# A change to a kernel

A Trainium2 kernel in Tile. Each change is traced through the code before it is run; then its result is given, and at the end why.

## The inputs

From the reference program:

~~~python
D_MODEL = 2048
BATCH = 1
SEQ = 512
DEPTH = 1
CHUNK = 64
MEM_TOKENS = 256
NORM_EPS = 1e-6
GDN_HEAD_DIM = 128
GDN_WIDTH = D_MODEL // 2
GDN_HEADS = GDN_WIDTH // GDN_HEAD_DIM
GDN_CONV = 4
GDN_COLS = 4 * GDN_WIDTH + 2 * GDN_HEADS
RWKV_HEAD_DIM = 64
RWKV_WIDTH = D_MODEL - GDN_WIDTH
RWKV_HEADS = RWKV_WIDTH // RWKV_HEAD_DIM
RWKV_DECAY_RANK = 64
RWKV_AAA_RANK = 64
RWKV_GATE_RANK = 160
RWKV_GN_EPS = 64e-5
RWKV_COLS = 3 * RWKV_WIDTH + RWKV_DECAY_RANK + RWKV_AAA_RANK + RWKV_GATE_RANK
IN_PROJ_COLS = GDN_COLS + RWKV_COLS
XA_HEADS = 4
XA_HEAD_DIM = D_MODEL // XA_HEADS
D_FF = 4 * D_MODEL
kernel_name = "hybrid_gdn_rwkv7_xattn_block"
~~~

The reference program's inputs, by name, type and shape:

~~~text
x: float32 [1, 512, 2048]
mem: float32 [1, 256, 2048]
norm_mix: float32 [1, 2048]
w_in: float32 [1, 2048, 7472]
gdn_conv_w: float32 [1, 4, 3072]
gdn_A_log: float32 [1, 8]
gdn_dt_bias: float32 [1, 8]
gdn_norm_w: float32 [1, 128]
rwkv_mu: float32 [1, 3360]
rwkv_w0: float32 [1, 1024]
rwkv_w2: float32 [1, 64, 1024]
rwkv_a0: float32 [1, 1024]
rwkv_a2: float32 [1, 64, 1024]
rwkv_g2: float32 [1, 160, 1024]
rwkv_k_k: float32 [1, 1024]
rwkv_k_a: float32 [1, 1024]
rwkv_r_k: float32 [1, 16, 64]
rwkv_ln_w: float32 [1, 1024]
rwkv_ln_b: float32 [1, 1024]
w_out: float32 [1, 2048, 2048]
norm_xattn: float32 [1, 2048]
norm_mem: float32 [1, 2048]
xattn_wq: float32 [1, 2048, 2048]
xattn_wk: float32 [1, 2048, 2048]
xattn_wv: float32 [1, 2048, 2048]
xattn_wo: float32 [1, 2048, 2048]
norm_mlp: float32 [1, 2048]
mlp_w_up: float32 [1, 2048, 8192]
mlp_w_down: float32 [1, 8192, 2048]
norm_final: float32 [2048]
~~~

## The kernel

This version passes the check below. Parts that the changes do not touch are left out, as marked.

~~~python
import math
from contextlib import ExitStack
import numpy as np
import concourse.bass as bass
import concourse.tile as tile
from concourse import mybir
F32 = mybir.dt.float32
F32R = mybir.dt.float32r
AF = mybir.ActivationFunctionType
ALU = mybir.AluOpType
AX = mybir.AxisListType
PSUM = bass.MemoryType.PSUM
DRAM = bass.MemoryType.DRAM
P = 128
T = 512
M = 256
KD = 16
GH = 8
NIN = 59
C = math.exp(-0.5)
CST = {}
# ... lines 22 to 28 stand in the diff
PRM = {}
_off = 0
for _n, _w in (("norm_mix", 16), ("norm_xattn", 16), ("norm_mem", 16), ("norm_mlp", 16),
               ("norm_final", 16), ("mu", 27), ("w0", 8), ("a0", 8), ("kk", 8), ("ka", 8),
               ("rk", 8), ("lnw", 8), ("lnb", 8), ("conv", 96), ("gnw", 1), ("dtb", 1),
# ... lines 34 to 37 left out
def constants():
    c = np.zeros((P, NCST), np.float32)
    def put(name, a):
        o, w = CST[name]
        c[:, o:o + w] = a
    i = np.arange(P)
    put("ident", np.eye(P))
    put("ones", 1.0)
    j = np.arange(64)
    st = (j[:, None] < j[None, :]).astype(np.float32)
    inc = (j[:, None] <= j[None, :]).astype(np.float32)
    put("mA", np.tile(np.concatenate([st, inc], 1), (2, 1)))
    def level(n, s):
        a = np.arange(n)
        blk = a[:, None] // (2 * s) == a[None, :] // (2 * s)
        return (blk & (a[:, None] % (2 * s) >= s) & (a[None, :] % (2 * s) < s)).astype(np.float32)
    put("lv64", np.concatenate([np.tile(level(64, 16 << l), (2, 1)) for l in range(2)], 1))
# ... lines 55 to 61 stand in the diff
    V, S, GP, PE = nc.vector, nc.scalar, nc.gpsimd, nc.tensor
    es = ExitStack()
    pc = es.enter_context(tc.tile_pool(name="pc", bufs=1))
    pd = es.enter_context(tc.tile_pool(name="pd", bufs=1, space=DRAM))
    ps = es.enter_context(tc.tile_pool(name="ps", bufs=1, space=PSUM))
    pw = es.enter_context(tc.tile_pool(name="pw", bufs=1))
    pa = es.enter_context(tc.tile_pool(name="pa", bufs=1))
    pq_cm = tc.tile_pool(name="pq", bufs=1)
    pq = pq_cm.__enter__()
    prm = pc.tile([P, NPRM], F32, name="prm")
    nc.sync.dma_start(prm, I["prm"])
    NC0 = 256
    cst0 = pc.tile([P, NC0], F32, name="cst0")
    cst = pq.tile([P, NCST - NC0], F32, name="cst")
    def K(name):
        o, w = CST[name]
        return cst0[:, o:o + w] if o < NC0 else cst[:, o - NC0:o - NC0 + w]
    def col(name, i=0):
        o, w = PRM[name]
        return prm[:, o + i:o + i + 1]
    def cols(name):
# ... lines 83 to 96 stand in the diff
        PE.matmul(o, l, r, start=start, stop=stop)
    def rsq(o, x, scale, eps):
        S.activation(o, x, AF.Ln, bias=eps, scale=scale)
        S.activation(o, o, AF.Exp, scale=-0.5)
    def split(src, hi, lo, gain=None):
        if gain is None:
            S.copy(hi, src)
            V.tensor_tensor(out=lo, in0=src, in1=hi.bitcast(F32), op=ALU.subtract)
        else:
            S.activation(hi, src, AF.Copy, scale=gain)
            V.scalar_tensor_tensor(out=lo, in0=src, scalar=gain, in1=hi.bitcast(F32),
# ... lines 108 to 110 left out
    def wraw():
        wcnt[0] += 1
        return tile_of(pw, [P, 1024], F32, "wraw", f"wraw{wcnt[0]}", NWR)
    def wsplit():
        scnt[0] += 1
        return (tile_of(pw, [P, 1024], F32R, "whi", f"whi_{scnt[0]}", NWS),
                tile_of(pw, [P, 1024], F32R, "wlo", f"wlo_{scnt[0]}", NWS))
    def wload(src):
        raw = wraw()
        nc.sync.dma_start(raw if len(src.shape) == 2 else raw.rearrange("p (a b) -> p a b", b=P), src)
# ... lines 121 to 123 left out
    def gemm(pt, wsrc, nk, hi, lo):
        for h in range(nk // 8):
            wh, wl = wload(wsrc[:, h * 1024:(h + 1) * 1024] if nk > 8 else wsrc)
            for kk in range(8):
                k = h * 8 + kk
                sl = slice(kk * P, (kk + 1) * P)
# ... lines 130 to 132 left out
    clock = dict.fromkeys(("PE", "DVE", "ACT", "POOL", "SP"), 0.0)
    landed, seen, slot, holder, turns = {}, {}, {}, {}, {}
    state = {"table": "", "dma": 0.0, "shape": None}
    CROSS = 150.0
    def tile_of(pool, shape, dt, tag, nm, bufs):
        t = pool.tile(shape, dt, tag=tag, name=nm, bufs=bufs)
        turns[tag] = turns.get(tag, -1) + 1
        slot[t.tensor.name] = (tag, turns[tag] % bufs)
        holder[tag, turns[tag] % bufs] = t.tensor.name
        return t
# ... lines 143 to 147 left out
    class Lane:
        def __init__(self, eng, key, wait=0.0, margin=0.0):
            self.eng, self.key, self.slack = eng, key, (wait, margin)
        def __getattr__(self, nm):
            def op(*a, **k):
                aps = [x for x in list(a) + [k[n] for n in sorted(k) if n != "out"] if isinstance(x, bass.AP)]
                out = k["out"] if "out" in k else aps.pop(0)
                return self.key, nm, getattr(self.eng, nm), a, k, out, aps, self.slack
            return op
    SL, SM = Lane(nc.sync, "SP", wait=6000.0), Lane(nc.sync, "SP", margin=2500.0)
    DV, AC, GS, TE, SY = (Lane(e, k) for e, k in ((V, "DVE"), (S, "ACT"), (GP, "POOL"), (PE, "PE"), (nc.sync, "SP")))
    def cost(op):
        eng, nm, _, a, k, out, ins, _ = op
        n = out.free_size()
# ... lines 162 to 174 stand in the diff
                return 60 + 0.3 * n
            if nm == "tensor_scalar":
                return 210 + 0.45 * n
            if nm == "tensor_tensor_scan":
                return 90 + 2.2 * n
            return 190 + 1.05 * n if nm == "scalar_tensor_tensor" else 154 + 1.05 * n
        if eng == "ACT":
            need = {AF.Tanh: "e", AF.Ln: "l", AF.Exp: "e"}.get(a[2] if len(a) > 2 else None)
            return (140 + 0.885 * n + 80 * sum(isinstance(x, bass.AP) for x in k.values())
                    + (40 if len(a) > 2 else 0) + (1283 if need and need != state["table"] else 0))
        if eng == "POOL":
            return 116 + 0.75 * n if nm == "memset" else 235 + 2.3 * n
        return 100.0
    def start(op):
        eng, out = op[0], where(op[5])
        t = clock[eng]
        for b, log in [(where(i), landed) for i in op[6]] + [(out, landed), (out, seen)]:
            x, by = log.get(b, (0.0, eng))
            if eng == "SP" and by == "DMA" and b == out and log is landed:
                continue
            t = max(t, x + op[7][0] + (0.0 if by == eng else CROSS))
        return t
    def issue(op):
        eng, nm, f, a, k, out, ins, slack = op
        t = start(op)
        d = cost(op)
        f(*a, **k)
        if eng == "SP":
            clock[eng] = t + (620 if any(x.tensor.name[:2] in ("bg", "nd") for x in [out] + ins) else 330)
            size = math.prod(out.shape) * 4
            state["dma"] = max(state["dma"], t + 330) + size / 300
            t, eng = max(state["dma"] + 700, t + 2900) + slack[1], "DMA"
        else:
            t += d
            clock[eng] = t
        if eng == "PE":
            state["shape"] = None if ins[0].dtype == F32R else (ins[0].partition_size(), ins[0].free_size())
        if eng == "ACT" and len(a) > 2 and a[2] in (AF.Tanh, AF.Ln, AF.Exp):
            state["table"] = "l" if a[2] == AF.Ln else "e"
        landed[where(out)] = (t, eng)
        for i in ins:
            b = where(i)
            if seen.get(b, (0.0, 0))[0] < t:
                seen[b] = (t, eng)
    events = set()
    chains = []
    def chain(gen, rank, done=None):
        chains.append([gen, rank, done, None, None])
    def after(*ev):
        return lambda: ev in events
    def run():
        while chains:
            best = None
            for c in list(chains):
                while c[3] is None:
                    if c[4] is not None:
# ... lines 231 to 235 left out
                    except StopIteration:
                        chains.remove(c)
                        if c[2] is not None:
                            events.add(c[2])
# ... lines 240 to 244 left out
                if c[3] is None:
# ... lines 246 to 248 left out
                if best is None or key < best[0]:
# ... lines 250 to 257 left out
        yield AC.activation(o, x, AF.Ln, bias=eps, scale=scale)
# ... lines 259 to 262 left out
    def split_(src, hi, lo, gain=None):
        if gain is None:
            yield AC.copy(hi, src)
            yield DV.tensor_tensor(out=lo, in0=src, in1=hi.bitcast(F32), op=ALU.subtract)
        else:
            yield AC.activation(hi, src, AF.Copy, scale=gain)
            yield DV.scalar_tensor_tensor(out=lo, in0=src, scalar=gain, in1=hi.bitcast(F32),
                                          op0=ALU.mult, op1=ALU.subtract)
    lock = []
# ... lines 272 to 274 left out
        hi, lo = (tile_of(pm, [P, 512], F32R, t, f"{t}_{pt.tensor.name}", 1) for t in ("sumh", "suml"))
        yield from split_(sq, hi, lo)
        yield TE.matmul(pt, which, lo, start=True, stop=False)
        yield TE.matmul(pt, which, hi, start=False, stop=True)
        lock.pop()
    def act_tile(nm, dt=F32R):
# ... lines 281 to 285 left out
    pm_cm = tc.tile_pool(name="pm", bufs=1)
    pm = pm_cm.__enter__()
    cnt = [0]
    def tl(tag, w=512, bufs=1, shape=None):
        cnt[0] += 1
        return tile_of(pm, shape or [P, w], F32, tag, f"{tag}_{cnt[0]}", bufs)
# ... lines 292 to 311 left out
    def rawload(i):
# ... lines 313 to 315 left out
        o = raws[i] if len(wq[i][1].shape) == 2 else raws[i].rearrange("p (a b) -> p a b", b=M)
        return SY.dma_start(o, wq[i][1])
    def loader():
        w = nm = 0
        for i, (kind, _) in enumerate(wq):
            yield lambda: i in raws
            if kind == "w":
                if w in (2, 3):
                    hi, lo = (tile_of(pm, [P, 1024], F32R, t, f"w{t}", 1) for t in ("BK", "AR", "GA", "GB")[2 * w - 4:2 * w - 2])
# ... lines 325 to 329 left out
                if w in piece:
                    yield after("piece", w)
                    yield from split_(raws[i][:, 512:], hi[:, 512:], lo[:, 512:])
                else:
                    yield from split_(raws[i], hi, lo)
# ... lines 335 to 337 left out
            else:
                yield from (memory if kind == "m" else squares)(nm % 4, raws[i])
                nm += 1
# ... lines 341 to 344 left out
    def consts():
        yield lambda: len(xr) == KD
        yield SY.dma_start(cst0, I["cst"][:, 0:NC0])
        yield SY.dma_start(cst, I["cst"][:, NC0:])
        events.add(("consts",))
    def late(i):
        yield lambda: len(xr) == KD and i - 1 in raws
        yield rawload(i)
    def pieces():
        for i in piece:
            halves[i] = hi, lo = wsplit()
            yield from split_(piece[i], hi[:, 0:512], lo[:, 0:512])
            events.add(("piece", i))
    def half(i):
        return lambda: i in halves and (i not in piece or ("piece", i) in events)
    xhi, xlo = [], []
    acc = tl("r")
# ... lines 362 to 368 stand in the diff
            hi, lo = act_tile(f"xhi{k}"), act_tile(f"xlo{k}")
            yield from split_(xr[k], hi, lo, col("norm_mix", k))
            xhi.append(hi)
            xlo.append(lo)
            if k + XA < KD:
                yield xload(k + XA)
    def xsum():
        yield AC.activation(rstd[:, 0:1], b_one, AF.Ln)
        for k in range(KD):
            yield lambda: len(xhi) > k
            if k == 0:
                yield AC.activation(acc, xr[k], AF.Square)
            else:
                sq = short()
                yield AC.activation(sq, xr[k], AF.Square)
                yield DV.tensor_tensor(out=acc, in0=acc, in1=sq, op=ALU.add)
        yield after("consts")
        pt = psb("pss", "scr", 1)
        yield TE.matmul(pt, ones, acc, start=True, stop=True)
        yield from rsq_(rstd, pt, 1.0 / 2048, b_eps6)
    dp = pq.tile([P, 28], F32, name="dp")
    omu, nA = dp[:, 0:27], dp[:, 27:28]
    hw0, ha0, hka, hgnw, hconv = (cols(n) for n in ("w0", "a0", "ka", "gnw", "conv"))
    onesr = pq.tile([P, P], F32R, name="onesr")
    bonesr = pq.tile([P, P], F32R, name="bonesr")
    def derived():
        yield DV.tensor_scalar(out=omu, in0=cols("mu"), scalar1=-1.0, scalar2=1.0, op0=ALU.mult, op1=ALU.add)
        for t in (hw0, ha0, hka, hgnw, hconv):
            yield DV.tensor_scalar(out=t, in0=t, scalar1=0.5, scalar2=None, op0=ALU.mult)
        yield after("consts")
        yield DV.tensor_copy(onesr, ones)
        yield DV.memset(bonesr.bitcast(F32), 0.0)
        for h in (slice(0, 64), slice(64, 128)):
            yield DV.tensor_copy(bonesr[h, h], ones[h, h])
    ybuf = [pm.tile([P, 515], F32, name=f"y{i}") for i in range(NY)]
    yfree = list(range(NY))
    ys = {}
    def evict(n, pt):
        yield after("rstd")
        yield lambda: bool(yfree)
        b = yfree.pop(0)
        yield DV.tensor_tensor(out=ybuf[b][:, 3:515], in0=pt, in1=rstd, op=ALU.mult)
        ys[n] = b
        events.add(("py", n))
# ... lines 413 to 433 left out
    def projections():
# ... lines 435 to 453 left out
        for i, (n, h) in enumerate(kpo):
# ... lines 455 to 470 left out
            khl.append(t)
            chain(kevict(n, pt, t[:, 0:M], t[:, M:2 * M]), 0)
        for i in range(2 * KD):
            n, g = i // 2, i % 2
            yield after("kp", KD - 2 + i) if i < 2 else after("kq", i - 2)
# ... lines 476 to 478 left out
            for hh, pt in enumerate(pts):
                for d in range(4):
                    k = g * 8 + hh * 4 + d
                    sl = slice((hh * 4 + d) * P, (hh * 4 + d + 1) * P)
                    ab = [TE.matmul(pt, wh[:, sl], khl[k], start=d == 0, stop=d == 3),
                          TE.matmul(pt[:, 0:M], wl[:, sl], khl[k][:, 0:M], start=False, stop=False)]
# ... lines 485 to 487 left out
    def kevict(n, pt, hi, lo):
        if n == 0:
            yield after("mrs")
        else:
            yield after("kp", n - 1)
        u, t, mw = rstd[:, M:2 * M], ybuf[macc[0]][:, 0:M], ybuf[macc[0]][:, M:2 * M]
        yield AC.copy(u, pt[:, M:2 * M])
        yield DV.tensor_tensor(out=t, in0=pt[:, 0:M], in1=u, op=ALU.add)
        yield DV.tensor_tensor(out=t, in0=t, in1=mw, op=ALU.mult)
        yield from split_(t, hi, lo)
        events.add(("kp", n))
        if n == KD - 1:
            yield after("mrs", 1)
            yfree.append(macc[0])
    def qevict(i, pts):
        yield lambda: bool(yfree)
        b = yfree.pop(0)
        for hh, pt in enumerate(pts):
            o = ybuf[b][:, hh * M:(hh + 1) * M]
            yield AC.copy(o, pt[:, 0:M])
            yield DV.tensor_tensor(out=o, in0=o, in1=pt[:, M:2 * M], op=ALU.add)
        events.add(("kq", i))
        yield SY.dma_start(KQd[i // 2][:, i % 2 * 512:i % 2 * 512 + 512], ybuf[b][:, 0:512])
        yfree.append(b)
    def shiftmix(n, mi, o):
        yield after("py", n)
        y = ybuf[ys[n]]
        yield AC.activation(o, y[:, 2:514], AF.Copy, scale=col("mu", mi))
# ... lines 516 to 523 stand in the diff
        R = tl("gE")
        yield DV.memset(R, 0.0)
        rs128 = tl("bon")
        g8 = slice(32, 40)
        b8 = slice(64, 72)
        yield after("rstd")
        yield AC.activation(nA, col("alog"), AF.Exp)
        yield DV.tensor_scalar(out=nA, in0=nA, scalar1=-1.0, scalar2=None, op0=ALU.mult)
        yield DV.memset(rs128[g8, :], 1.0)
# ... lines 533 to 540 stand in the diff
        yield DV.tensor_scalar(out=sg1, in0=sg1, scalar1=0.5, scalar2=0.5, op0=ALU.mult, op1=ALU.add)
        yield from split_(sg1, sgh, sgl)
        events.add(("lowrank",))
        yield from shiftmix(2, 2, y2)
        yield AC.activation(y2[0:32, :], y2[0:32, :], AF.Tanh, scale=0.5)
        yield AC.activation(R[b8, :], y2[b8, :], AF.Tanh, scale=0.5)
        yield DV.tensor_scalar(out=y2[0:32, :], in0=y2[0:32, :], scalar1=0.5, scalar2=0.5,
                               op0=ALU.mult, op1=ALU.add)
        yield AC.copy(sst[0:32, :], y2[0:32, :])
        yield AC.copy(sst[64:96, :], y2[0:32, :])
        yield DV.tensor_tensor(out=y2[0:32, :], in0=y2[0:32, :], in1=sst[0:32, :].bitcast(F32), op=ALU.subtract)
        yield AC.copy(sst[32:64, :], y2[0:32, :])
        x_, e_ = short(t="st"), tl("gkn")
        yield DV.tensor_scalar(out=x_[g8, :], in0=y2[g8, :], scalar1=col("dtb")[g8, :], scalar2=None, op0=ALU.add)
        yield DV.scalar_tensor_tensor(out=e_[g8, :], in0=x_[g8, :], scalar=-1.0, in1=x_[g8, :],
                                      op0=ALU.mult, op1=ALU.min)
        yield AC.activation(e_[g8, :], e_[g8, :], AF.Exp)
        yield AC.activation(e_[g8, :], e_[g8, :], AF.Ln, bias=b_one[g8, :])
        yield DV.scalar_tensor_tensor(out=x_[g8, :], in0=x_[g8, :], scalar=0.0, in1=e_[g8, :],
                                      op0=ALU.max, op1=ALU.add)
        yield DV.tensor_scalar(out=x_[g8, :], in0=x_[g8, :], scalar1=nA[g8, :], scalar2=None, op0=ALU.mult)
        yield DV.tensor_tensor_scan(out=R[g8, :], data0=rs128[g8, :], data1=x_[g8, :], initial=0.0,
                                    op0=ALU.mult, op1=ALU.add)
        R3 = R.rearrange("p (c t) -> p c t", t=P)
        tail = tl("gqn")
        t3 = tail.rearrange("p (c t) -> p c t", t=P)
        yield DV.tensor_tensor(out=t3[g8], in0=R3[g8, :, P - 1:P].broadcast_to([8, 4, P]),
                               in1=R3[g8], op=ALU.subtract)
        yield AC.activation(R[96:104, :], tail[g8, :], AF.Exp)
        yield DV.tensor_scalar(out=R[b8, :], in0=R[b8, :], scalar1=0.5, scalar2=0.5, op0=ALU.mult, op1=ALU.add)
        pt = psb("prt", "scg", 1)
        for c in range(4):
            yield TE.transpose(pt[:, c * P:(c + 1) * P], R[:, c * P:(c + 1) * P], ident)
        yield SY.dma_start(Rd, R[32:96, :])
        yield DV.tensor_copy(RT, pt.rearrange("p (c a b) -> p c a b", a=4, b=32)[:, :, 1:4, 0:8])
    hA, hB = HALF = slice(0, 64), slice(64, 128)
    solving = []
    TAU = [0] * 4 + [1] * 4
    def pairs(*lists):
        for i in range(0, max(map(len, lists)), 2):
            for l in lists:
                yield from l[i:i + 2]
    WTz = pq.tile([P, 7, P], F32, name="WTz")
    BTz = pq.tile([P, 7, P], F32, name="BTz")
    TtG = pq.tile([P, 4, P], F32, name="TtG")
# ... lines 586 to 604 left out
    def inverse_blocks(nm, store, m, tags, temps, ready, out, moved=False):
# ... lines 606 to 630 left out
        for t, dst in (("T", Tm), ("U", Tt)):
            full = views(bg[m, t])[0]
            n = m // 2
            for z in (0, 1):
                if t == "T" or not moved:
                    yield SM.dma_start(dst[HALF[z]], full[:, z * n:z * n + n, :])
                else:
                    for c in (0, n // 2):
                        yield SM.dma_start(dst[HALF[z ^ (c > 0)], c:c + n // 2, :],
                                           full[:, z * n + c:z * n + c + n // 2, :])
        out += [Tm, Tt]
    def inverse_levels(nm, Tm, Tt, N3, tags, big):
# ... lines 643 to 645 left out
        def prod(a, b, out, l, r):
            return TE.matmul(out[HALF[b]], l[HALF[a]], r[HALF[a]], start=True, stop=True)
        for l in range(2):
            mk = K("lv64")[:, l * 64:(l + 1) * 64].unsqueeze(1).broadcast_to([P, 2, 64])
            xt = tl(tags[0])
            X = v(xt)
            px = [psb(f"{nm}x{l}", "mg"), psb(f"{nm}w{l}", "mg")]
            pr = lambda c, r: prod(r, r ^ c // 2, col64(px[c // 2], c % 2), N3[:, c, r * 64:r * 64 + 64], Tm[:, c, :])
            yield from pairs([pr(*x) for x in L], [pr(*x) for x in H])
            for f in (0, 1):
                yield DV.tensor_tensor(out=X[:, f * 2:f * 2 + 2], in0=v(px[f])[:, 0:2], in1=mk, op=ALU.mult)
            A, B = psb(f"{nm}u{l}", "mg"), psb(f"{nm}t{l}", "mg")
            tx = lambda c, a, b, o, n: prod(a, b, col64(o, n), Tt[:, c, :], X[:, c, :])
            xt_ = lambda c, a, b, o, n: prod(a, b, col64(o, n), X[:, c, :], Tt[:, c, :])
            if l == 0:
                yield from pairs([tx(c, r, r, A, 4 + c) for c, r in L] + [xt_(c, r, r, A, c) for c, r in L + H],
# ... lines 662 to 665 left out
                for a, b, x in ((hA, hB, 64), (hB, hA, 0)):
                    yield AC.copy(big[b, 2:4, x:x + 64], Tt[a, 2:4])
        yield from pairs([p for c in (0, 1) for p in (tx(c, 0, 0, A, c), xt_(c, 1, 1, A, c))],
                         [p for c in (2, 3) for p in (tx(c, 1, 0, B, c - 2), xt_(c, 0, 1, B, c - 2))])
        for f, pt in ((0, A), (2, B)):
            yield DV.tensor_tensor(out=Tm[hA, f:f + 2], in0=Tm[hA, f:f + 2], in1=v(pt)[hA, 0:2], op=ALU.add)
        for f, pt, x in ((0, A, Tt[hB, 0:2]), (2, B, big[hB, 2:4, 64:128])):
            yield DV.tensor_tensor(out=big[hB, f:f + 2, 64:128], in0=x, in1=v(pt)[hB, 0:2], op=ALU.add)
        ys_ = [prod(0, 1, col64(B, 4 + c), N3[:, c, 64:128], Tm[:, c, :]) for c in range(4)]
        us = [xt_(c, c // 2, 0, (A, B)[c // 2], 2 + c % 2) for c in (0, 2, 1, 3)]
        for p in zip(us, ys_):
            yield from p
        Y = xt[:, 256:512]
        yield DV.tensor_copy(Y[hB], B[hB, 256:512])
        for f, pt, x in ((0, A, Tt[hA, 0:2]), (2, B, big[hA, 2:4, 0:64])):
            yield DV.tensor_tensor(out=big[hA, f:f + 2, 0:64], in0=x, in1=v(pt)[hA, 2:4], op=ALU.add)
        for c in range(4):
            yield TE.matmul(col64(A, 4 + c)[hA], Y[hB, c * 64:(c + 1) * 64], big[hB, c, 64:128], start=True, stop=True)
        yield DV.tensor_copy(big[hA, :, 64:128], v(A[:, 256:512])[hA])
# ... lines 685 to 705 stand in the diff
        E2 = tl("E2")
        yield AC.activation(E2, Lg, AF.Exp, scale=-1.0)
        k_ = tl("k")
        yield from shiftmix(base + 1, 4 + 3 * j, k_)
        sq = short()
        yield AC.activation(sq, k_, AF.Square, scale=col("kk", j))
        pn = psb(f"pn{j}")
        yield from sums_(pn, bonesr, sq)
        kp = tl("kp")
# ... lines 715 to 720 stand in the diff
        yield from shiftmix(base, 3 + 3 * j, r_)
        v_ = tl("v")
# ... lines 723 to 729 stand in the diff
        yield DV.scalar_tensor_tensor(out=kE, in0=kk, scalar=0.5, in1=E2, op0=ALU.mult, op1=ALU.mult)
        AR = tl("AR", shape=[P, 8, 2, 64])
        yield DV.scalar_tensor_tensor(out=AR[:, :, 0, :], in0=c3(kk), scalar=-1.0, in1=E1[:, :, 0:64],
                                      op0=ALU.mult, op1=ALU.mult)
        yield DV.tensor_tensor(out=AR[:, :, 1, :], in0=c3(r_), in1=E1[:, :, 1:65], op=ALU.mult)
        for h, a, b in ((hA, 0, 1), (hB, 1, 0)):
            yield DV.scalar_tensor_tensor(out=BK[h, :, a, :], in0=c3(tA)[h], scalar=1.0, in1=c3(kE)[h],
                                          op0=ALU.add, op1=ALU.mult)
            yield DV.tensor_tensor(out=BK[h, :, b, :], in0=c3(kp)[h], in1=c3(E2)[h], op=ALU.mult)
        flat = lambda a: a.rearrange("p a b -> p (a b)")
        G = [tl(f"G{nm}", shape=[P, 8, P]) for nm in "AB"]
        GA, GB = G
        for q in range(2):
            pgs = [psb(f"pg{nm}{j}_{q}") for nm in "AB"]
            for c in range(4):
                for pg, h in zip(pgs[::-1], (hB, hA)):
                    yield TE.matmul(pg[:, c * P:(c + 1) * P], flat(BK[h, q * 4 + c]), flat(AR[h, q * 4 + c]),
                                    start=True, stop=True)
            for pg, g in zip(pgs, G):
                yield DV.tensor_tensor(out=g[:, q * 4:q * 4 + 4, :], in0=pg.rearrange("p (c t) -> p c t", t=P),
                                       in1=K("mA").unsqueeze(1).broadcast_to([P, 4, P]), op=ALU.mult)
        def store(full):
            yield SY.dma_start(full[:, 0:8, :], GA[hA, :, 0:64])
            yield SY.dma_start(full[:, 8:16, :], GB[hB, :, 0:64])
        inv = []
        chain(inverse_blocks(f"ri{j}", store, 16, ("k", "r", "E2"), lambda: (short(), short(240)), lambda: True, inv,
                             True), 1, ("ri", j))
        yield DV.scalar_tensor_tensor(out=kp, in0=r_, scalar=col("rk", j), in1=kp, op0=ALU.mult, op1=ALU.mult)
        pb = psb(f"pb{j}")
        yield from sums_(pb, bonesr, kp)
        if j:
            yield after("end", j - 1)
        bon = tl("bon")
        yield DV.tensor_tensor(out=bon, in0=pb, in1=v_, op=ALU.mult)
        events.add(("bon", j))
        CS = [slice(c * 64, (c + 1) * 64) for c in range(8)]
        L4, H4 = [(h, c) for c in range(4) for h in (0, 1)], [(h, c) for c in range(4, 8) for h in (0, 1)]
        def prod(a, b, out, l, r):
            return TE.matmul(out[HALF[b]], l[HALF[a]], r[HALF[a]], start=True, stop=True)
        Kt = tl("Kt")
        pks = [psb(f"pk{nm}_{j}") for nm in "AB"]
        for c in range(8):
            for h, pk in zip((hB, hA), pks[::-1]):
                yield TE.transpose(pk[:, CS[c]], flat(BK[h, c]), ident[h, h])
        for h, x, y, pk in ((hA, 0, hB, pks[0]), (hB, 64, hA, pks[1])):
# ... lines 775 to 778 left out
        pv = psb(f"pv{j}")
        pat = [psb(f"pat{j}"), psb(f"pau{j}", "scr", 1)]
        tr = lambda h, c: prod(h, h ^ TAU[c], pat[TAU[c]][:, CS[c % 4]], AR[:, c, 0, :], ident[:, HALF[h]])
        vs = [prod(h, 1 - h, pv[:, CS[c]], v_[:, CS[c]], K("cen")) for h, c in L4 + H4]
        yield from pairs([tr(*x) for x in L4], vs)
        yield from (tr(*x) for x in H4)
        UV = tl("BK", shape=[P, 2, 512])
        U, VV = UV[:, 0], UV[:, 1]
        yield AC.copy(VV, pv)
        At = tl("kp")
        for f in (0, 1):
            yield AC.copy(At[:, f * 256:f * 256 + 256], pat[f][:, 0:256])
        pak, pkv = [psb(f"pak{j}"), psb(f"pal{j}", "scr", 1)], psb(f"pkv{j}")
        kv = lambda h, c: prod(1 - h, 1 - h ^ (1 - TAU[c]), pak[1 - TAU[c]][:, CS[c % 4]], G[h][:, c, 0:64], VV[:, CS[c]])
        yield from pairs([kv(*x) for x in H4], [kv(*x) for x in L4] +
                         [prod(1 - h, h, pkv[:, CS[c]], Kt[:, CS[c]], VV[:, CS[c]]) for h, c in (L4 + H4)[:14]])
        AkV = tl("tA")
        for f in (0, 1):
            yield AC.copy(AkV[:, f * 256:f * 256 + 256], pak[1 - f][:, 0:256])
        Qs = tl("Qs")
        yield DV.tensor_tensor(out=c3(Qs)[:, 1:8], in0=c3(pkv)[:, 0:7],
                               in1=lam[:, 0:7].unsqueeze(2).broadcast_to([P, 7, 64]), op=ALU.mult)
# ... lines 801 to 804 left out
        yield after("ri", j)
        Tt = inv[1]
        Tm = inv[0]
        for l in range(2):
            X = c3(tl("k"))
            mk = K("lv64")[:, l * 64:(l + 1) * 64].unsqueeze(1).broadcast_to([P, 4, 64])
            px = [psb(f"ri{j}x{l}"), psb(f"ri{j}w{l}")]
            pr = lambda h, c: prod(h, h ^ TAU[c], px[TAU[c]][:, CS[c % 4]], G[h][:, c, 0:64], Tm[:, c, :])
            yield from pairs([pr(*x) for x in L4], [pr(*x) for x in H4])
            for f in (0, 1):
                yield DV.tensor_tensor(out=X[:, f * 4:f * 4 + 4], in0=c3(px[f])[:, 0:4], in1=mk, op=ALU.mult)
            p2 = psb(f"ri{j}u{l}")
            up = [prod(h ^ TAU[c], h ^ TAU[c], p2[:, CS[c]], X[:, c, :], Tt[:, c, :]) for h, c in L4 + H4]
            if l == 0:
                p1 = [psb(f"ri{j}s{l}", "scr", 1), psb(f"ri{j}t{l}")]
                pr = lambda h, c: prod(h ^ TAU[c], h, p1[TAU[c]][:, CS[c % 4]], Tt[:, c, :], X[:, c, :])
                yield from pairs([pr(*x) for x in L4] + up, [pr(*x) for x in H4])
                for f in (0, 1):
                    c = slice(f * 4, f * 4 + 4)
                    yield DV.tensor_tensor(out=Tm[:, c], in0=Tm[:, c], in1=c3(p1[f])[:, 0:4], op=ALU.add)
            else:
                pov = psb(f"pov{j}")
# ... lines 827 to 833 stand in the diff
        l, r = ([p for x in z for p in pr(*x)] for z in (L4, H4))
        yield from pairs(l[0::2] + l[5::2], r[0::2] + r[1::2])
        for h in (0, 1):
            for f in (0, 1):
                c = slice(f * 4 or 1, f * 4 + 4)
                yield AC.copy(WTz[HALF[h], c.start - 1:c.stop - 1, h * 64:h * 64 + 64],
                              c3(pq_[f])[HALF[h], c.start - f * 4 + 4:8])
        for f in (0, 1):
            yield DV.tensor_copy(U[:, f * 256:f * 256 + 256], pq_[f][:, 0:256])
        if j < 7:
            chain(rwkv(j + 1), 3)
        lgs = tile_of(pm, [P, 3 * P], F32R, "lgs", f"lgs{j}", 1)
        yield AC.copy(lgs[0:96, 0:2 * P], lg[0:96, :])
        yield AC.copy(lgs[96:128, 0:P], lg[96:128, 0:P])
        yield DV.tensor_tensor(out=lgs[:, 2 * P:3 * P], in0=lg[:, 0:P], in1=lgs[:, 0:P].bitcast(F32), op=ALU.subtract)
        yield DV.tensor_tensor(out=lgs[64:96, P:2 * P], in0=lg[64:96, P:2 * P], in1=lgs[64:96, P:2 * P].bitcast(F32),
                               op=ALU.subtract)
        for c in range(7):
            if c > 0:
                p1 = psb(f"rs1_{j}_{c}", "scr", 1)
                yield TE.matmul(p1[:, 0:64], WTz[:, c - 1, :], Qs[:, CS[c]], start=True, stop=True)
                yield DV.tensor_tensor(out=U[:, CS[c]], in0=p1[:, 0:64], in1=U[:, CS[c]], op=ALU.add)
            p3 = psb(f"rs3_{j}_{c}", "scr", 1)
            lm, nx = lam[:, c:c + 1], CS[c + 1]
            if c > 0:
                yield DV.scalar_tensor_tensor(out=Qs[:, nx], in0=Qs[:, CS[c]], scalar=lm, in1=Qs[:, nx],
                                              op0=ALU.mult, op1=ALU.add)
            yield TE.matmul(p3[:, 0:64], BTz[:, c, :], U[:, CS[c]], start=True, stop=True)
            yield DV.scalar_tensor_tensor(out=Qs[:, nx], in0=p3[:, 0:64], scalar=lm, in1=Qs[:, nx],
                                          op0=ALU.mult, op1=ALU.add)
# ... lines 864 to 878 stand in the diff
        pvr = psb(f"pvr{j}", "scr", 1)
        yield from sums_(pvr, bonesr, sq)
        yield from rsq_(sq, pvr, 1.0 / 64, b_gn)
        pg = psb(f"pgt{j}", "scr", 1)
        gh, gl, gs = lgs[:, 0:P], lgs[:, 2 * P:3 * P], lgs[0:96, P:2 * P]
        for n, (l, r) in enumerate(((gh, sgh), (gh, sgl), (gl, sgh), (gs, sst[0:96]))):
            yield TE.matmul(pg, l, r, start=n == 0, stop=n == 3)
        yield DV.tensor_tensor(out=cen, in0=cen, in1=sq, op=ALU.mult)
        yield AC.activation(cen, cen, AF.Identity, scale=col("lnw", j), bias=col("lnb", j))
        yield DV.tensor_tensor(out=cen, in0=cen, in1=bon, op=ALU.add)
        yield DV.tensor_tensor(out=cen, in0=pg, in1=cen, op=ALU.mult)
        events.add(("end", j))
        yield SL.dma_start(mixd[8 + j], cen)
    def gdn(h):
# ... lines 893 to 895 left out
        def conv(i, s, tag):
            yield after("py", base + i)
# ... lines 898 to 904 left out
            yfree.append(ys.pop(base + i))
# ... lines 906 to 909 left out
        def normed(x, bias, tag, nm):
            sq = gsh()
            yield AC.activation(sq, x, AF.Square)
            pn = psb(f"gn{h}_{nm}", "mg")
            yield from sums_(pn, onesr, sq)
            yield from rsq_(sq, pn, 1.0, b_eps6, bias)
# ... lines 916 to 918 left out
        yield after("rows")
        yield after("zeros")
        E, B = tl("gE"), tl("gqd")
        yield SL.dma_start(E, Rd[h:h + 1, :].broadcast_to([P, T]))
        yield SL.dma_start(B, Rd[32 + h:33 + h, :].broadcast_to([P, T]))
# ... lines 924 to 928 left out
        for c in range(4):
            cs = slice(c * P, (c + 1) * P)
# ... lines 931 to 934 left out
        yield GS.tensor_tensor(out=c3(Es), in0=c3(E), in1=K("sneg").unsqueeze(1).broadcast_to([P, 4, P]), op=ALU.mult)
        kn = yield from normed(k_, None, "gkn", 0)
        kb = tl("gk")
        yield DV.tensor_tensor(out=kb, in0=kn, in1=B, op=ALU.mult)
        pkk = psb(f"pkk{h}", "mg")
        for c in range(4):
            cs = slice(c * P, (c + 1) * P)
            yield TE.matmul(pkk[:, cs], kn[:, cs], kb[:, cs], start=True, stop=True)
        NTm = Es
        yield DV.tensor_tensor(out=NTm, in0=pkk, in1=Es, op=ALU.mult)
# ... lines 945 to 953 left out
        yield DV.tensor_tensor(out=wd, in0=kb, in1=EG, op=ALU.mult)
        yield DV.tensor_tensor(out=qd, in0=qn, in1=EG, op=ALU.mult)
        pqk = psb(f"pqk{h}", "mg")
        for c in range(4):
            cs = slice(c * P, (c + 1) * P)
            yield TE.matmul(pqk[:, cs], kn[:, cs], qn[:, cs], start=True, stop=True)
        Aq = tl("gAq")
        yield DV.tensor_tensor(out=Aq, in0=pqk, in1=E, op=ALU.mult)
        pkt = psb(f"pkt{h}", "mg")
        for c in range(4):
            cs = slice(c * P, (c + 1) * P)
            yield TE.transpose(pkt[:, cs], kn[:, cs], ident)
        kt = tl("gkt")
        yield DV.tensor_tensor(out=c3(kt), in0=c3(pkt), in1=RT[:, :, 2, h:h + 1].broadcast_to([P, 4, P]), op=ALU.mult)
# ... lines 968 to 970 left out
        for c in range(4):
            cs = slice(c * P, (c + 1) * P)
            yield TE.transpose(pvt[:, cs], v_[:, cs], ident)
        vb = tl("gv")
        yield DV.tensor_tensor(out=c3(vb), in0=c3(pvt), in1=RT[:, :, 1, h:h + 1].broadcast_to([P, 4, P]), op=ALU.mult)
# ... lines 976 to 978 left out
        yield AC.activation(zt, z, AF.Tanh, scale=0.5)
        zs = tl("gz")
        yield DV.scalar_tensor_tensor(out=zs, in0=zt, scalar=1.0, in1=z, op0=ALU.add, op1=ALU.mult)
# ... lines 982 to 987 left out
        for c in range(4):
            cs = slice(c * P, (c + 1) * P)
# ... lines 990 to 1008 left out
        po = psb(f"gpo{h}", "scg", 1)
        for c in range(4):
            cs = slice(c * P, (c + 1) * P)
# ... lines 1012 to 1021 left out
        yield DV.tensor_tensor(out=o, in0=o, in1=sq, op=ALU.mult)
        yield DV.scalar_tensor_tensor(out=o, in0=o, scalar=hgnw, in1=zs, op0=ALU.mult, op1=ALU.mult)
# ... lines 1024 to 1082 left out
    ph = es.enter_context(tc.tile_pool(name="ph", bufs=1, reuse_waits="tile"))
    hres = [ph.tile([P, T], F32, tag=f"h{k}", name=f"h{k}", bufs=1) for k in range(16)]
    def btile(nm, dt=F32R):
# ... lines 1086 to 1094 left out
    def put(i, k, src):
        t = comb[i][k]
        S.copy(t[:, HA], src)
        V.tensor_tensor(out=t[:, HB], in0=src, in1=t[:, HA].bitcast(F32), op=ALU.subtract)
    def sub(o, a, b):
        V.tensor_tensor(out=o, in0=a, in1=b, op=ALU.subtract)
# ... lines 1101 to 1114 left out
    def strassen(nm, pool, src, ks, done, used=None, first=False, wide=(), sums=None):
        w = len(ks) * P
        def raw(p_, tag, bufs, i):
            cnt[0] += 1
            r = p_.tile([P, 1024], F32, tag=tag, name=f"{tag}_{cnt[0]}", bufs=bufs)[:, 0:w] \
                if p_ is pw else p_.tile([P, pool[1]], F32, tag=tag, name=f"{tag}_{cnt[0]}", bufs=bufs)[:, 0:w]
# ... lines 1121 to 1148 left out
        def add(o, a, b, op=ALU.add):
            V.tensor_tensor(out=o, in0=a, in1=b, op=op)
# ... lines 1151 to 1262 left out
        for mt, pt in enumerate(banks.pop(n)):
# ... lines 1264 to 1311 left out
    for p in range(8):
        xs = [None, None]
        def used(i):
# ... lines 1315 to 1320 left out
            elif i == T2 and p == 0:
                spread((B21, 6), (B21, 7))
                sqsum.append(ph.tile([P, T], F32, tag="acc", name="acc1", bufs=1))
# ... lines 1324 to 1351 left out
        V.tensor_scalar(out=rcol, in0=rcol, scalar1=512.0 ** -0.5, scalar2=None, op0=ALU.mult)
        V.tensor_scalar(out=nrcol, in0=rcol, scalar1=-1.0, scalar2=None, op0=ALU.mult)
# ... lines 1354 to 1428 left out
        V.tensor_tensor(out=hres[n], in0=hres[n], in1=pt, op=ALU.add)
# ... lines 1430 to 1444 left out
    pu_cm = tc.tile_pool(name="pu", bufs=1, reuse_waits="tile")
    pu = pu_cm.__enter__()
# ... lines 1447 to 1525 left out
        pt = psb("pss3")[:, HA]
        mm(pt, ones, acc[:, half], start=True, stop=False)
        mm(pt, ones, sq, start=False, stop=True)
# ... lines 1529 to 1531 left out
        V.scalar_tensor_tensor(out=h, in0=h, scalar=col("norm_final", n), in1=rstd[:, half],
                               op0=ALU.mult, op1=ALU.mult)
# ... lines 1534 to 1562 left out
def layout(inputs):
# ... lines 1564 to 1587 left out
    def put(name, arr, rows=slice(0, P)):
        o, n = PRM[name]
        prm[rows, o:o + n] = arr
# ... lines 1591 to 1647 left out
~~~

## The check

Each version is built for the chip and then run in the instruction-level simulator with its race detector on. The run must end, and the outputs must be finite and agree with the reference within bounds. A version can fail by a data race, a semaphore race, a deadlock, NaN or inf, wrong values, a read of memory that it has not written, or a refusal by the build. The simulator fills memory that was never written with NaN and refuses most reads of bytes that still belong to an earlier tile. Tile gives a tile its slot at its first write; tiles of one tag take their slots in the order in which the code first writes them, while other ready work may be reordered; a deadlock over slots is found when the kernel is built.

## Change 1, to the kernel above

~~~diff
--- before.py
+++ after.py
@@ -22,7 +22,7 @@
 _off = 0
 for _n, _w in (("ident", 128), ("ones", 128), ("mA", 128),
                ("lv64", 2 * 64), ("cen", 64), ("sneg", 128), ("mbias", 128),
-               ("rst64", 512)):
+               ("rst64", 256)):
     CST[_n] = (_off, _w)
     _off += _w
 NCST = _off
@@ -55,7 +55,7 @@
     put("cen", np.tile(np.eye(64) - 1.0 / 64, (2, 1)))
     put("sneg", -(i[:, None] < i[None, :]).astype(np.float32))
     put("mbias", np.where(i[:, None] <= i[None, :], 1e30, -1e30))
-    put("rst64", np.tile((np.arange(512) % 64 != 0).astype(np.float32), (P, 1)))
+    put("rst64", np.tile((np.arange(256) % 64 != 0).astype(np.float32), (P, 1)))
     return c
 def build(tc, I, out):
     nc = tc.nc
@@ -83,14 +83,10 @@
         o, w = PRM[name]
         return prm[:, o:o + w]
     ident, ones = K("ident"), K("ones")
-    def cbias(v, nm):
-        t = pc.tile([P, 1], F32, name=f"cb_{nm}")
-        V.memset(t, float(v))
-        return t
-    b_eps6 = cbias(1e-6, "e6")
-    b_gn = cbias(64e-5, "gn")
-    b_one = cbias(1.0, "one")
-    b_lq = cbias(-0.5 * math.log(128.0), "lq")
+    cb = pc.tile([P, 4], F32, name="cb")
+    b_eps6, b_gn, b_one, b_lq = (cb[:, i:i + 1] for i in range(4))
+    for b, v in ((b_eps6, 1e-6), (b_gn, 64e-5), (b_one, 1.0), (b_lq, -0.5 * math.log(128.0))):
+        V.memset(b, float(v))
     def psb(nm, tag="mx", bufs=2):
         return tile_of(ps, [P, 512], F32, tag, nm, bufs)
     def mm(o, l, r, start=True, stop=True):
@@ -162,13 +158,13 @@
         if eng == "PE":
             l = ins[0]
             if l.dtype == F32R:
-                return n * 0.417 + (13.3 if state["shape"] is None else 120.0)
+                return n * (0.417 if l.partition_size() > 64 else 0.215) + (13.3 if state["shape"] is None else 120.0)
             sh = (l.partition_size(), l.free_size())
             sw = 0 if state["shape"] == sh or sh == (128, 128) else 100
             if nm == "transpose":
                 return sw + (110 if sh[0] > 64 else 40)
             if sh == (64, 64):
-                return sw + (32 if op[5].tensor.name[:2] in ("ri", "gi", "pa", "pv", "pu", "pw", "pk") else 59)
+                return sw + (32 if op[5].tensor.name[:2] in ("ri", "gi", "pa", "pv", "pu", "pw", "pk", "po", "pp") else 59)
             return sw + (115 if sh[0] < 128 and n == 128 else 2 * max(n * 0.84, 114))
         if eng == "DVE":
             if nm == "memset":
@@ -362,7 +358,7 @@
     xr = {}
     XA = 8
     def xload(k):
-        xr[k] = tl(("gq", "gk", "gv", "gz", "gkn", "gqn", "gEs", "gEG", "gqd", "gAq", "gkt", "tA", "E2", "k", "kp", "Kt")[k])
+        xr[k] = tl(("gq", "gk", "gv", "gz", "gkn", "gqn", "gEs", "gEG", "gqd", "gAq", "gkt", "Qs", "E2", "k", "kp", "Kt")[k])
         return SY.dma_start(xr[k], I["xT"][:, k, :])
     def xin():
         for k in range(KD):
@@ -516,8 +512,7 @@
         yield DV.scalar_tensor_tensor(out=o, in0=y[:, 3:515], scalar=omu[:, mi:mi + 1],
                                       in1=o, op0=ALU.mult, op1=ALU.add)
         yfree.append(ys.pop(n))
-    wa = pq.tile([P, T], F32, name="wa")
-    sgh, sgl, sst = (pq.tile([P, T], F32R, name=n) for n in ("sgh", "sgl", "sst"))
+    wah, wal, sgh, sgl, sst = (pq.tile([P, T], F32R, name=n) for n in ("wah", "wal", "sgh", "sgl", "sst"))
     RT = pq.tile([P, 4, 3, 8], F32, name="RT")
     Rd = pd.tile([64, T], F32, name="Rd", tag="Rd")
     def rows():
@@ -533,8 +528,10 @@
         for c in range(4):
             yield DV.memset(rs128[g8, c * P:c * P + 1], 0.0)
         yield after("derived")
+        wa = tl("gEs")
         yield from shiftmix(0, 0, wa)
         yield AC.activation(wa[0:64, :], wa[0:64, :], AF.Tanh)
+        yield from split_(wa, wah, wal)
         sg1, y2 = tl("gAq"), tl("gkt")
         yield from shiftmix(1, 1, sg1)
         yield AC.activation(sg1, sg1, AF.Tanh, scale=0.5)
@@ -685,21 +682,29 @@
     def rwkv(j):
         base = 3 + 7 * j
         js = slice(j * P, (j + 1) * P)
-        lw = tl("lw", P)
+        lw = tl("tA")[:, 0:P]
         yield SM.dma_start(lw, I["w2a2"][:, js])
         c3 = lambda a: a.rearrange("p (c t) -> p c t", t=64)
         yield after("lowrank")
         yield after("zeros")
         pW, pA = psb(f"pW{j}"), psb(f"pA{j}")
-        yield TE.matmul(pW, lw[0:64, :], wa[0:64, :], start=True, stop=True)
-        yield TE.matmul(pA, lw[64:128, :], wa[64:128, :], start=True, stop=True)
+        yield lambda: not lock
+        lock.append(j)
+        lwh, lwl = (tile_of(pm, [P, 512], F32R, t, f"{t}_lw{j}", 1)[:, 0:P] for t in ("sumh", "suml"))
+        yield from split_(lw, lwh, lwl)
+        for n, (l, r) in enumerate(((lwh, wah), (lwh, wal), (lwl, wah))):
+            for pt, h in ((pW, slice(0, 64)), (pA, slice(64, 128))):
+                yield TE.matmul(pt, l[h, :], r[h, :], start=n == 0, stop=n == 2)
+        lock.pop()
         tw = short()
         yield AC.activation(tw, pW, AF.Tanh, scale=0.5, bias=hw0[:, j:j + 1])
         tA = tl("tA")
         yield AC.activation(tA, pA, AF.Tanh, scale=0.5, bias=ha0[:, j:j + 1])
         yield DV.tensor_scalar(out=tw, in0=tw, scalar1=-0.5 * C, scalar2=-0.5 * C, op0=ALU.mult, op1=ALU.add)
         Lg = short()
-        yield DV.tensor_tensor_scan(out=Lg, data0=K("rst64"), data1=tw, initial=0.0, op0=ALU.mult, op1=ALU.add)
+        for c in (slice(i * 256, i * 256 + 256) for i in range(2)):
+            yield DV.tensor_tensor_scan(out=Lg[:, c], data0=K("rst64"), data1=tw[:, c], initial=0.0,
+                                        op0=ALU.mult, op1=ALU.add)
         E1 = tl("E1", shape=[P, 8, 65])
         yield DV.memset(E1[:, :, 0:1], 1.0)
         yield AC.activation(E1[:, :, 1:65], c3(Lg), AF.Exp)
@@ -715,6 +720,7 @@
         yield DV.tensor_scalar(out=kp, in0=tA, scalar1=-1.0, scalar2=hka[:, j:j + 1], op0=ALU.add, op1=ALU.mult)
         yield DV.scalar_tensor_tensor(out=kp, in0=kp, scalar=1.0, in1=k_, op0=ALU.add, op1=ALU.mult)
         yield from rsq_(sq, pn, 1.0, b_eps6)
+        events.add(("front", j))
         kk = short()
         yield DV.scalar_tensor_tensor(out=kk, in0=k_, scalar=col("kk", j), in1=sq, op0=ALU.mult, op1=ALU.mult)
         r_ = tl("r")
@@ -723,7 +729,7 @@
         yield from shiftmix(base + 2, 5 + 3 * j, v_)
         if j:
             yield after("po", j - 1)
-        lam = tl("lam", 8, 2)
+        lam = tl("lam", 8)
         yield DV.tensor_copy(lam.unsqueeze(2), E1[:, :, 64:65])
         BK = tl("BK", shape=[P, 8, 2, 64])
         kE = short()
@@ -827,7 +833,9 @@
                 yield from pairs(up, [prod(1 - h, h, pov[:, CS[c]], VV[:, CS[c]], G[h][:, c, 64:128]) for h, c in L4 + H4])
             yield DV.tensor_tensor(out=Tt, in0=Tt, in1=c3(p2), op=ALU.add)
         ov = tl("Kt")
-        yield AC.copy(ov, pov)
+        SWAP = ((slice(0, P), slice(0, P), slice(0, 256)), (hA, hB, slice(256, 512)), (hB, hA, slice(256, 512)))
+        for o, i, c in SWAP:
+            yield AC.copy(ov[i if c.start else o, c], pov[o, c])
         pq_ = [psb(f"pu{j}"), psb(f"pwt{j}")]
         pr = lambda h, c: (prod(h ^ TAU[c], h, pq_[TAU[c]][:, CS[c % 4]], Tt[:, c, :], AkV[:, CS[c]]),
                            prod(h ^ TAU[c], h, pq_[TAU[c]][:, CS[c % 4 + 4]], At[:, CS[c]], Tt[:, c, :]))
@@ -864,15 +872,19 @@
         p1 = psb(f"rs1_{j}_7", "scr", 1)
         yield TE.matmul(p1[:, 0:64], WTz[:, 6, :], Qs[:, CS[7]], start=True, stop=True)
         yield DV.tensor_tensor(out=U[:, CS[7]], in0=p1[:, 0:64], in1=U[:, CS[7]], op=ALU.add)
-        po = psb(f"po{j}", "scr", 1)
-        for c in range(7, 0, -1):
-            for a in HALF:
-                yield TE.matmul(po[a, CS[c]], Qs[a, CS[c]], AR[a, c, 1, :], start=c == 7, stop=False)
-        for c in range(8):
-            for a, g in zip(HALF, G):
-                yield TE.matmul(po[a, CS[c]], U[a, CS[c]], g[a, c, 64:128], start=False, stop=c == 7)
+        if j < 7:
+            yield after("front", j + 1)
+        pos = [psb(f"po{j}", "scr", 1), psb(f"pp{j}")]
+        oq = lambda h, c: TE.matmul(pos[TAU[c]][HALF[h ^ TAU[c]], CS[c % 4]], Qs[HALF[h], CS[c]], AR[HALF[h], c, 1, :],
+                                    start=c in (3, 7), stop=False)
+        ou = lambda h, c: TE.matmul(pos[TAU[c]][HALF[h ^ TAU[c]], CS[c % 4]], U[HALF[h], CS[c]],
+                                    G[h][HALF[h], c, 64:128], start=False, stop=c in (3, 7))
+        of = lambda f, *cs: [f(h, c) for c in cs for h in (0, 1)]
+        yield from pairs(of(oq, 7, 6, 5, 4), of(oq, 3, 2, 1) + of(ou, 0))
+        yield from pairs(of(ou, 4, 5, 6, 7), of(ou, 1, 2, 3))
         cen = short(t="st")
-        yield DV.tensor_tensor(out=cen, in0=po, in1=ov, op=ALU.add)
+        for o, i, c in SWAP:
+            yield DV.tensor_tensor(out=cen[o, c], in0=pos[c.start > 0][i, 0:256], in1=ov[i, c], op=ALU.add)
         events.add(("po", j))
         sq = tl("Qs")
         yield AC.activation(sq, cen, AF.Square)
~~~

### Trace

1. The hunks in order.
- `rst64` shrinks from 512 to 256 columns in `CST` and in `constants()`; it is the last entry, so no other offset moves.
- Four `[P,1]` bias tiles become columns of one tile `cb`.
- `cost`: estimates only; they alter the order in which chains are issued.
- `xload` slot 11 moves from tag "tA" to "Qs".
- `wa` becomes `tl("gEs")` inside `rows`, split into new `pq` tiles `wah`, `wal`.
- `lw` becomes 128 columns of a "tA" tile, split into "sumh"/"suml" under `lock`; `pW`, `pA` each get three float32r matmuls.
- The scan is cut into two 256-column halves.
- New event `("front", j)`; `lam` drops to one buffer.
- `ov` is copied with halves swapped for columns 256:512.
- `po` becomes `pos` = one "scr" bank and one "mx" bank (`pp`); `cen` is added in three pieces.

2. The scan. `rst64` is 0 at columns 0, 64, 128, 192. The recurrence is `data0*state + data1`, so column 256 already reset in the old form. Two halves with `initial=0.0` give the same `Lg`, shapes 256 against 256. The `cb` columns are each set by a memset before any chain runs.

3. `wa`. `shiftmix(0, 0, wa)` writes all 128 partitions by 512 columns before the Tanh and `split_`. `wah`, `wal` are written ahead of `events.add(("lowrank",))`, and `rwkv` reads them after `after("lowrank")`. Can `wa` evict `xr[6]` on "gEs"? `rows` passes `after("rstd")` first, which by its name follows `xsum`, the last reader of every `xr[k]`. Can `gdn` hold "gEs" meanwhile? Its `Es` writes follow `after("rows")`.

4. `lw` on "tA". `lw = tl("tA")` and its DMA stand at the head of `rwkv`, before any wait; this is why `xr[11]` leaves "tA". `xr[11]` on "Qs" is finished long before `Qs = tl("Qs")` in `rwkv(0)`. For j+1 the previous "tA" holder is `AkV` of j, read by the `pq_` products, which are issued before `chain(rwkv(j + 1), 3)`. `lw`'s last reader is `split_`, ahead of `tA = tl("tA")`. The order lw, tA, AkV, lw has no cycle.

5. The low-rank products. `lwh`, `lwl` are written on columns 0:128, all partitions, and only those are read. `lock.pop()` follows the six matmuls, so `sums_` cannot take "sumh" between split and use. `pW` uses rows 0:64, `pA` rows 64:128: two row tiles, two live "mx" tiles, so two banks. Each has one `start` (n=0) and one `stop` (n=2). hi·hi + hi·lo + lo·hi omits only lo·lo. The float32r operands come from `AC.copy` and `DV.tensor_tensor`. A 64-row float32r stationary at partition 64 is new; tile position 64 is among the allowed 0/32/64/96, and the Trainium skill does not say more about this dtype there.

6. `lam` with one buffer. `lam` of j+1 is written after `after("po", j)`. The last readers of `lam` j are the `Qs` updates in `for c in range(7)`, issued before `("po", j)` is added. Tile orders that write after those reads.

7. Does the "mx" tag (two slots) survive the new `pp`? `rwkv(j+1)` runs beside the tail of `rwkv(j)`. It takes `pW`, `pA`, then `pn`, and reads `pn` in `rsq_` just before `("front", j+1)`. `pp{j}` is created only after `after("front", j + 1)`, when none of the three has an unissued reader. The next "mx" tiles of j+1 are `pgs`, behind `after("po", j)`, which follows the `cen` reads of `pp`. Is the wait cyclic? `front` needs "lowrank", "zeros", `lock` and `("py", base+1)`; j holds no lock and no `ybuf` at that point. For j=7 the wait is skipped. Other users of "mx" in the projections are in lines left out.

8. Accumulation in `pos[0]` (c=0..3, output partitions HALF[h], columns c·64). The Trainium skill, "PSUM — Partial Sum Buffer", says a first-of-group matmul clears the bits over the whole bank on the quadrants it writes, and later matmuls overwrite where the bit is clear. `pairs` emits oq7 (h0,h1), oq3 (h0,h1), oq6, oq2, oq5, oq1, oq4, ou0. oq3 starts: h0 clears quadrants 0–1, h1 quadrants 2–3, without touching each other. oq2, oq1 overwrite columns 128:192, 64:128. ou0 overwrites 0:64, right since `Qs` chunk 0 has no term. ou1, ou2, ou3 accumulate. No second start lands on any quadrant of the bank.

9. `pos[1]` (c=4..7, partitions HALF[h^1], columns (c%4)·64). oq7 starts at columns 192:256; oq6, oq5, oq4 overwrite; ou4..ou7 add; `stop` is on ou7, issued last. Head h sits on the opposite half. Columns 256:512 of both banks are never read.

10. The swap by hand. `pov` holds head h on HALF[h] (`prod(1 - h, h, ...)`). Entry 1: `c.start` is 0, so `ov[all, 0:256] = pov[all, 0:256]`. Entry 2: `ov[hB, 256:512] = pov[hA, 256:512]`, head 0. Entry 3: `ov[hA, 256:512] = pov[hB, 256:512]`, head 1. Then `cen[hA, 256:512] = pos[1][hB, 0:256] + ov[hB, 256:512]`: head 0 plus head 0, column 256+64k matching chunk 4+k. `cen[hB, ...]` likewise pairs head 1. Both inputs start on the same partition, one from PSUM and one from SBUF, so the two-SBUF-input quadrant rule is not engaged. All of `ov` and `cen` is written before being read.

11. Row tiles in one bank. The Trainium skill, "PSUM — Partial Sum Buffer", warns that different row tiles must not write one bank at once, and measured the error on one bank × quadrant. In `pos[0]` row half h writes quadrants of half h; in `pos[1]` it writes half h^1. Within a bank each quadrant therefore sees one row tile only. The old `po` had row half a on output half a in one bank; the crossed form goes to a separate bank, so h1 of c=7 and h0 of c=3 never share one.

12. Space. `pq` gains 2048 bytes (`wah`+`wal` for `wa`) and loses 1024 (`cst`); `pc` loses three small tiles; `pm` loses "lw" (512 bytes) and one `lam` buffer (32 bytes). The net is about 400 bytes per partition; the total cannot be formed from the printed lines. No PSUM tag is new.

13. Weighing. No step reached a failure. The riskiest new access is `pp{j}` sharing the two "mx" slots with `rwkv(j+1)`, closed by `yield after("front", j + 1)` and `yield after("po", j - 1)`. Remaining doubt lies in the roughly 400 extra bytes, the 64-row float32r matmuls, and the altered issue order acting on unprinted chains. The version is expected to pass.

Verdict before the run: it passes the check (chance of passing: 77 in 100).

### Result

The version passed the check. It also gave the right result on a Trainium2 chip.

## Why change 1 passed

A near version failed with a data race:

~~~text
PsumBankConflict: PSUM bank conflict (core 0): PE WRITE(po0_1767) and the earlier PE WRITE(po0_1767) both use PSUM bank 4, partitions 0-31, and nothing orders them: the earlier instruction is PE instruction #844 and engine PE is only synchronized with PE instructions through #835. PSUM collision: two Tensor Engine matmuls from different row tiles (stationary operands at SBUF partitions 64 and 0, tiling mode 64x64) write the same PSUM bank quadrant (partitions 0-63 and 0-63) without ordering. The PE array runs different row tiles of one tiling mode concurrently; on trn2 this is NRT error 1004 (PSUM_COLLISION) at 4 or more fp32 columns per matmul and silently wrong sums at 1-2 columns.
[cut]
~~~

From that version to this one (the hunks that bear on the fault; 14 others are left out):

~~~diff
--- before.py
+++ after.py
@@ -726,5 +730,5 @@
         if j:
             yield after("po", j - 1)
-        lam = tl("lam", 8, 2)
+        lam = tl("lam", 8)
         yield DV.tensor_copy(lam.unsqueeze(2), E1[:, :, 64:65])
         BK = tl("BK", shape=[P, 8, 2, 64])
@@ -869,9 +873,11 @@
         yield TE.matmul(p1[:, 0:64], WTz[:, 6, :], Qs[:, CS[7]], start=True, stop=True)
         yield DV.tensor_tensor(out=U[:, CS[7]], in0=p1[:, 0:64], in1=U[:, CS[7]], op=ALU.add)
-        po = psb(f"po{j}", "scr", 1)
-        oq = lambda h, c: TE.matmul(po[HALF[h ^ TAU[c]], CS[c]], Qs[HALF[h], CS[c]], AR[HALF[h], c, 1, :],
-                                    start=c == 7, stop=False)
-        ou = lambda h, c: TE.matmul(po[HALF[h ^ TAU[c]], CS[c]], U[HALF[h], CS[c]], G[h][HALF[h], c, 64:128],
-                                    start=False, stop=c == 7)
+        if j < 7:
+            yield after("front", j + 1)
+        pos = [psb(f"po{j}", "scr", 1), psb(f"pp{j}")]
+        oq = lambda h, c: TE.matmul(pos[TAU[c]][HALF[h ^ TAU[c]], CS[c % 4]], Qs[HALF[h], CS[c]], AR[HALF[h], c, 1, :],
+                                    start=c in (3, 7), stop=False)
+        ou = lambda h, c: TE.matmul(pos[TAU[c]][HALF[h ^ TAU[c]], CS[c % 4]], U[HALF[h], CS[c]],
+                                    G[h][HALF[h], c, 64:128], start=False, stop=c in (3, 7))
         of = lambda f, *cs: [f(h, c) for c in cs for h in (0, 1)]
         yield from pairs(of(oq, 7, 6, 5, 4), of(oq, 3, 2, 1) + of(ou, 0))
~~~

The most exposed place is the output accumulation in `rwkv`. With `TAU = [0] * 4 + [1] * 4`, `oq` and `ou` write output partitions `HALF[h ^ TAU[c]]` from stationary rows `HALF[h]`. Chunks 4 to 7 are crossed and chunks 0 to 3 are straight.

The near version put both kinds into one tile, `po[HALF[h ^ TAU[c]], CS[c]]`. `pairs` emits c=7 (h=0, h=1), then c=3 (h=0, h=1). So rows 64:128 of c=7 write partitions 0:64, and the next matmul, rows 0:64 of c=3, writes partitions 0:64 of the same bank. This is likely the pair in the message: "stationary operands at SBUF partitions 64 and 0", output "partitions 0-63 and 0-63".

The rule comes from the message. The Trainium skill, "PSUM — Partial Sum Buffer", also records this collision for one bank × quadrant. The vendor sentence it quotes is wider and covers the whole bank.

`pos = [psb(f"po{j}", "scr", 1), psb(f"pp{j}")]`, indexed by `TAU[c]`, keeps it right. Each quadrant of each bank now receives one row tile only, and `start=c in (3, 7)` opens each bank once per half. The original kernel was protected by `po[a, CS[c]]` with rows `a`, never crossed. `after("front", j + 1)` keeps `pp` clear of the next head's "mx" tiles; no run of a version with `pp` but without that wait is shown.

The trace in hindsight. Step 11 decided it: it mapped row half to output quadrant in each bank of `pos` and saw that the crossed form needs its own bank. Steps 8 to 10 closed the accumulation and the swap. 

Step 3 guessed from the name that "rstd" follows `xsum`. Step 4 relied on the same unprinted ordering for `xr[11]`. Step 7 left the other "mx" users to left-out lines. Step 11 took the quadrant reading over the skill's wider whole-bank quote; the passing check and the correct chip run agree with it for this kernel. The result also settles the extra space, the 64-row float32r matmuls and the changed issue order.

To carry over. When a change crosses halves so that 64-row matmuls write output partitions other than their own rows, list for every PSUM bank which row tile writes each quadrant. Matmuls of one tiling mode from two row tiles into one bank quadrant collide unless something orders them, and PE program order does not.
